# Re-chunking of the head projections from four token chunks to three, with the startup schedule, row rescale and side-step queue rewritten to match

A Trainium2 kernel in Tile, reviewed for correctness before it was run.

## The reference

~~~python
import math
import jax, jax.numpy as jnp
from jax import lax
import numpy as np
D_MODEL = 1024
BATCH = 1
SEQ = 1024
DEPTH = 1
DEC_BATCH = 8
DEC_SEQ = 8
PAST_LEN = 8192
PAGE_SIZE = 128
N_MEM = 256
D_A = 384
D_B = 384
N_XHEADS = 4
XHEAD_DIM = 64
D_X = N_XHEADS * XHEAD_DIM
D_MIX = D_A + D_B + D_X
CONV_A = 3
CONV_B = 31
SPLIT_SIZES = (D_A, D_A, D_A, D_A, D_B, D_B, D_B, D_X, D_X)
D_IN = 4 * D_A + 3 * D_B + 2 * D_X
EPS = 1e-6
kernel_name = "hybrid_shortconv_conformer_memxattn_step"
def rmsnorm(x, g):
    xf = x.astype(jnp.float32)
    out = xf * lax.rsqrt(jnp.mean(xf * xf, axis=-1, keepdims=True) + EPS)
    return (out * g.astype(jnp.float32)).astype(x.dtype)
def layernorm(x, g, b):
    xf = x.astype(jnp.float32)
    mu = jnp.mean(xf, axis=-1, keepdims=True)
    xc = xf - mu
    out = xc * lax.rsqrt(jnp.mean(xc * xc, axis=-1, keepdims=True) + EPS)
    return (out * g.astype(jnp.float32) + b.astype(jnp.float32)).astype(x.dtype)
def causal_dwconv(ctx, x, w, b):
    k = w.shape[0]
    xp = jnp.concatenate([ctx, x], axis=1)
    y = lax.conv_general_dilated(
        xp, w[:, None, :].astype(xp.dtype), window_strides=(1,), padding='VALID',
        dimension_numbers=('NWC', 'WIO', 'NWC'), feature_group_count=x.shape[-1])
    return y + b, xp[:, xp.shape[1] - (k - 1):]
def mem_kv(mem, g_mem, w_mk, w_mv):
    m = rmsnorm(mem, g_mem)
    bsz = mem.shape[0]
    k = (m @ w_mk).reshape(bsz, N_MEM, N_XHEADS, XHEAD_DIM)
    v = (m @ w_mv).reshape(bsz, N_MEM, N_XHEADS, XHEAD_DIM)
    return k, v
def cross_attn(q, k, v):
    scores = jnp.einsum('bshd,bmhd->bhsm', q, k).astype(jnp.float32) * (XHEAD_DIM ** -0.5)
    p = jax.nn.softmax(scores, axis=-1).astype(v.dtype)
    out = jnp.einsum('bhsm,bmhd->bshd', p, v)
    return out.reshape(q.shape[0], q.shape[1], D_X)
def mixer_layer(x, ctx_a, ctx_b, mk, mv, g_norm, w_in, w_conv_a, b_conv_a,
                w_conv_b, b_conv_b, ln_g, ln_b, w_out):
    bsz, slen, _ = x.shape
    h = rmsnorm(x, g_norm)
    proj = h @ w_in
    parts = []
    off = 0
    for sz in SPLIT_SIZES:
        parts.append(proj[..., off:off + sz])
        off += sz
    bg_a, cg_a, v_a, z_a, a_b, g_b, z_b, q_x, z_x = parts
    conv_a, new_ctx_a = causal_dwconv(ctx_a, cg_a * v_a, w_conv_a, b_conv_a)
    out_a = bg_a * conv_a * jax.nn.silu(z_a)
    u_b = a_b * jax.nn.sigmoid(g_b)
    conv_b, new_ctx_b = causal_dwconv(ctx_b, u_b, w_conv_b, b_conv_b)
    out_b = jax.nn.silu(layernorm(conv_b, ln_g, ln_b)) * jax.nn.silu(z_b)
    q = q_x.reshape(bsz, slen, N_XHEADS, XHEAD_DIM)
    out_x = cross_attn(q, mk, mv) * jax.nn.silu(z_x)
    mixed = jnp.concatenate([out_a, out_b, out_x], axis=-1)
    return x + mixed @ w_out, new_ctx_a, new_ctx_b
def setup_inputs(seed: int = 0) -> dict:
    key = jax.random.key(seed)
    ks = jax.random.split(key, 24)
    f32 = jnp.float32
    nrm = lambda k, shape, s: jax.random.normal(k, shape, f32) * s
    return {
        "x_prompt": nrm(ks[0], (BATCH, SEQ, D_MODEL), 1.0),
        "x_sample": nrm(ks[1], (DEC_BATCH, DEC_SEQ, D_MODEL), 1.0),
        "state_conv_a": nrm(ks[2], (DEPTH, DEC_BATCH, CONV_A - 1, D_A), 1.0),
        "state_conv_b": nrm(ks[3], (DEPTH, DEC_BATCH, CONV_B - 1, D_B), 0.5),
        "cache_mem_k": nrm(ks[4], (DEPTH, DEC_BATCH, N_MEM, N_XHEADS, XHEAD_DIM), 1.0),
        "cache_mem_v": nrm(ks[5], (DEPTH, DEC_BATCH, N_MEM, N_XHEADS, XHEAD_DIM), 1.0),
        "mem_prompt": nrm(ks[6], (BATCH, N_MEM, D_MODEL), 1.0),
        "g_norm": 1.0 + nrm(ks[7], (DEPTH, D_MODEL), 0.02),
        "w_in": nrm(ks[8], (DEPTH, D_MODEL, D_IN), D_MODEL ** -0.5),
        "w_conv_a": nrm(ks[9], (DEPTH, CONV_A, D_A), CONV_A ** -0.5),
        "b_conv_a": nrm(ks[10], (DEPTH, D_A), 0.01),
        "w_conv_b": nrm(ks[11], (DEPTH, CONV_B, D_B), CONV_B ** -0.5),
        "b_conv_b": nrm(ks[12], (DEPTH, D_B), 0.01),
        "ln_g": 1.0 + nrm(ks[13], (DEPTH, D_B), 0.02),
        "ln_b": nrm(ks[14], (DEPTH, D_B), 0.01),
        "w_out": nrm(ks[15], (DEPTH, D_MIX, D_MODEL), D_MIX ** -0.5),
        "g_mem": 1.0 + nrm(ks[16], (DEPTH, D_MODEL), 0.02),
        "w_mem_k": nrm(ks[17], (DEPTH, D_MODEL, D_X), D_MODEL ** -0.5),
        "w_mem_v": nrm(ks[18], (DEPTH, D_MODEL, D_X), D_MODEL ** -0.5),
        "g_final": 1.0 + nrm(ks[19], (D_MODEL,), 0.02),
    }
def reference(x_prompt, x_sample, state_conv_a, state_conv_b, cache_mem_k, cache_mem_v,
              mem_prompt, g_norm, w_in, w_conv_a, b_conv_a, w_conv_b, b_conv_b,
              ln_g, ln_b, w_out, g_mem, w_mem_k, w_mem_v, g_final):
    yp, ys = x_prompt, x_sample
    bsz = x_prompt.shape[0]
    pa_list, pb_list, pk_list, pv_list, sa_list, sb_list = [], [], [], [], [], []
    for l in range(DEPTH):
        params = (g_norm[l], w_in[l], w_conv_a[l], b_conv_a[l], w_conv_b[l], b_conv_b[l],
                  ln_g[l], ln_b[l], w_out[l])
        mk_p, mv_p = mem_kv(mem_prompt, g_mem[l], w_mem_k[l], w_mem_v[l])
        ctx0_a = jnp.zeros((bsz, CONV_A - 1, D_A), yp.dtype)
        ctx0_b = jnp.zeros((bsz, CONV_B - 1, D_B), yp.dtype)
        yp, pa, pb = mixer_layer(yp, ctx0_a, ctx0_b, mk_p, mv_p, *params)
        ys, sa, sb = mixer_layer(ys, state_conv_a[l], state_conv_b[l],
                                 cache_mem_k[l], cache_mem_v[l], *params)
        pa_list.append(pa); pb_list.append(pb); pk_list.append(mk_p); pv_list.append(mv_p)
        sa_list.append(sa); sb_list.append(sb)
    y_prompt = rmsnorm(yp, g_final)
    y_sample = rmsnorm(ys, g_final)
    return (y_prompt, y_sample,
            jnp.stack(pa_list), jnp.stack(pb_list), jnp.stack(pk_list), jnp.stack(pv_list),
            jnp.stack(sa_list), jnp.stack(sb_list))
_first_inputs = setup_inputs
def setup_inputs(seed=0):
    import zlib
    import numpy as np
    out = dict(_first_inputs(seed))
    spreads = {}
    factors = {'b_conv_a': 109.007,
     'b_conv_b': 8.0,
     'ln_g': 81.419,
     'ln_b': 154.649,
     'g_mem': 23.548,
     'g_final': 22.63,
     'cache_mem_k': 5.137,
     'cache_mem_v': 4.243,
     'state_conv_a': 2.947}
    for name, (base, spread) in spreads.items():
        noise = np.random.default_rng([zlib.crc32(name.encode()), seed]).standard_normal(out[name].shape)
        drawn = base * np.exp(spread * noise) if base else spread * noise
        out[name] = __import__('jax').numpy.asarray(drawn.astype(out[name].dtype))
    for name, factor in factors.items():
        out[name] = (out[name] * factor).astype(out[name].dtype)
    return out
_narrow_inputs = setup_inputs
def setup_inputs(seed=0):
    out = dict(_narrow_inputs(seed))
    wider = {'state_conv_a': 3.38, 'b_conv_a': 3.37, 'ln_g': 3.38, 'ln_b': 3.39, 'g_final': 3.18}
    for name, times in wider.items():
        mean = out[name].mean()
        out[name] = (mean + times * (out[name] - mean)).astype(out[name].dtype)
    return out
_drawn_inputs = setup_inputs
def setup_inputs(seed=0):
    import zlib
    import numpy as np
    out = dict(_drawn_inputs(seed))
    spreads = {}
    factors = {}
    for name, (base, spread) in spreads.items():
        noise = np.random.default_rng([zlib.crc32(name.encode()), seed]).standard_normal(out[name].shape)
        drawn = base * np.exp(spread * noise) if base else spread * noise
        out[name] = __import__('jax').numpy.asarray(drawn.astype(out[name].dtype))
    for name, factor in factors.items():
        out[name] = (out[name] * factor).astype(out[name].dtype)
    return out
~~~

## The kernel before

This version passed the check below.

Parts that the change does not touch are left out, as marked.

~~~python
from collections import deque
from contextlib import ExitStack
import concourse.bass as bass
import concourse.tile as tile
from concourse import mybir
from concourse._compat import with_exitstack
from concourse.masks import make_identity
F32 = mybir.dt.float32
F32R = mybir.dt.float32r
AF = mybir.ActivationFunctionType
ALU = mybir.AluOpType
AX = mybir.AxisListType
D = 1024
KT = 8
SEQ = 1024
NB = 8
NS = 64
NT = SEQ + NS
NMEM = 256
EPS = 1e-6
SCALE = 0.125
NBIG = 45
A0, A1, A2, A3, A4, A5 = 2, 9, 5, 3, 3, 1
S0, S1, S2, S3 = 4, 3, 2, 2
L0, L1, L2 = 1, 3, 2
T1, T2 = 2, 2
TAPPRI = 100
WARM = 9
HEAD = [(0, 256), (256, 256), (512, 256), (768, 320)]
REST = [(0, 384), (384, 384), (768, 320)]
NHEAD = 4
RAW = 512
@with_exitstack
def hybrid_trunk_kernel(
    ctx: ExitStack,
    tc: tile.TileContext,
    x_prompt, x_sample, state_conv_a, state_conv_b, cache_mem_k, cache_mem_v, mem_prompt,
    g_norm, w_in, w_conv_a, b_conv_a, w_conv_b, b_conv_b, ln_g, ln_b, w_out, g_mem,
    w_mem_k, w_mem_v, g_final,
    y_prompt, y_sample, nca_p, ncb_p, nmk, nmv, nca_s, ncb_s,
):
    nc = tc.nc
    S, G, T = nc.scalar, nc.gpsimd, nc.tensor
    last_v = [None]
    class Vector:
        def __getattr__(self, op):
            f = getattr(nc.vector, op)
            def call(*a, **k):
                r = f(*a, **k)
                last_v[0] = r.ins
                return r
            return call
    V = Vector()
    cst = ctx.enter_context(tc.tile_pool(name="cst", bufs=1))
    sml = ctx.enter_context(tc.tile_pool(name="sml", bufs=3))
    big = ctx.enter_context(tc.tile_pool(name="big", bufs=NBIG))
    mmp = ctx.enter_context(tc.tile_pool(name="mmp", bufs=4, space=bass.MemoryType.PSUM))
    sdp = ctx.enter_context(tc.tile_pool(name="sdp", bufs=4, space=bass.MemoryType.PSUM))
    uid = [0]
    def nm(s):
        uid[0] += 1
        return f"{s}_{uid[0]}"
    def B(s, dt=F32, cols=NT):
        return big.tile([128, cols], dt, tag="b", name=nm(s))
    def SD():
        return sdp.tile([128, 512], F32, tag="s", name=nm("sd"))
    def MM():
        return mmp.tile([128, 512], F32, tag="m", name=nm("mm"))
    def SM(s, cols):
        return sml.tile([128, cols], F32, tag=f"{s}{cols}", name=nm(s))
    pe_t, dve_t = [0.0], [0.0]
    steps, taps = deque(), deque()
    def mm(out, lhsT, rhs, start, stop, cost):
        T.matmul(out, lhsT, rhs, start=start, stop=stop)
        pe_t[0] += cost
    def mm3(out, lhs, rhs, n, first, last):
        mm(out, lhs[0], rhs[0], first, last, max(n / 2.4, 107))
    def tr(out, in_, n):
        T.transpose(out, in_, ident[:n, :n])
        pe_t[0] += 107
    def dv(ns):
        dve_t[0] += ns
    def run_taps(n):
        if not taps:
            return
        anchor = last_v[0]
        with tc.issue_after(anchor), tc.high_priority(offset=-TAPPRI):
            for _ in range(min(n, len(taps))):
                taps.popleft()()
    def taps_per(n):
        return 3 if n < NHEAD else T1 if n < 11 else T2
    def side():
        if steps:
# ... lines 94 to 96 left out
    def mk(f, *a):
        return lambda: f(*a)
    def flush_steps():
        while steps:
            side()
    epst = cst.tile([128, 1], F32, name="epst")
    warm = cst.tile([128, 1], F32, name="warm")
    ident = cst.tile([128, 128], F32, name="ident")
    graw = cst.tile([8, 128], F32, name="graw")
    gT = cst.tile([128, 16], F32, name="gT")
    prm = [cst.tile([128, 54], F32, name=f"prm{j}") for j in range(3)]
    u_s = [cst.tile([128, 334], F32, name=f"us{j}") for j in range(3)]
    s_s = [cst.tile([128, 82], F32, name=f"ss{j}") for j in range(3)]
    qblk = cst.tile([128, 2, NB, 32], F32, name="qblk")
    gf = [None]
    def rstd_chain(ss, n, mean_n, rows=128):
        y = SM("y", n)
        S.activation(y[:rows], ss, AF.Sqrt, bias=epst[:rows], scale=1.0 / mean_n)
        v = SM("v", n)
        V.tensor_scalar(v[:rows], ss, 1.0 / mean_n, EPS, ALU.mult, ALU.add)
        y0 = SM("y0", n)
        V.reciprocal(y0[:rows], y[:rows])
        t = SM("t", n)
        V.tensor_tensor(t[:rows], y0[:rows], v[:rows], ALU.mult)
        t2 = SM("t2", n)
        V.tensor_tensor(t2[:rows], t[:rows], y0[:rows], ALU.mult)
        t3 = SM("t3", n)
        V.tensor_scalar(t3[:rows], t2[:rows], -0.5, 1.5, ALU.mult, ALU.add)
        dv(800)
        return y0, t3
    hh = [None] * KT
    hl = [None] * KT
    xt = [None] * 9
    xrows = [128] * 8 + [64]
    xcols = [i * 128 for i in range(9)]
    groups = [[0, 1], [2, 3], [4, 5], [6, 7, 8]]
    def x_src(i):
        return x_prompt[0, i * 128:(i + 1) * 128, :] if i < 8 else x_sample.rearrange("b t d -> (b t) d")
    def x_load(i):
        xt[i] = xt[i] or B("x", cols=D)
        if xrows[i] < 128:
            G.memset(xt[i][xrows[i]:], 0.0)
        nc.sync.dma_start(xt[i][:xrows[i]], x_src(i))
    class Norm:
        def __init__(self, ts, rows):
            self.ts, self.rows, self.n = ts, rows, len(ts)
            self.ss = SM("ss", self.n)
            if min(rows) < 128:
                G.memset(self.ss, 1.0)
        def square(self, i):
            r = self.rows[i]
            junk = B("junk", cols=D)
            S.activation(junk[:r], self.ts[i][:r], AF.Square, accum_out=self.ss[:r, i:i + 1])
        def square_v(self, i):
            junk = B("junk", cols=D)
            V.tensor_tensor_reduce(
                junk, self.ts[i], self.ts[i], 1.0, 0.0, ALU.mult, ALU.add, self.ss[:, i:i + 1]
            )
            dv(1130)
        def chain(self):
            self.y0, self.t3 = rstd_chain(self.ss, self.n, D)
        def factor(self):
            self.f = SM("f", self.n)
            V.tensor_tensor(self.f, self.y0, self.t3, ALU.mult)
        def scale_act(self, i):
            r, t = self.rows[i], self.ts[i]
            S.activation(t[:r], t[:r], AF.Copy, scale=self.f[:r, i:i + 1])
        def scale(self, i, eng=None):
            r, t = self.rows[i], self.ts[i]
            (eng or V).tensor_scalar(t[:r], t[:r], self.y0[:r, i:i + 1], self.t3[:r, i:i + 1], ALU.mult, ALU.mult)
            if eng is None:
                dv(660)
    def x_half(i, h, q):
        if h == 0:
            xt[i] = B("x", cols=D)
        q.dma_start(xt[i][:, h * 512:h * 512 + 512], x_src(i)[:, h * 512:h * 512 + 512])
    def rescale(k):
        a, b = hh[k][:, :RAW], hl[k][:, :RAW]
        t = B("t", cols=RAW)
        V.tensor_tensor(t, a.bitcast(F32), b.bitcast(F32), ALU.add)
        V.tensor_tensor(t, t, rrow[0][:, RAW:], ALU.mult)
        S.copy(a, t)
        V.tensor_sub(b, t, a.bitcast(F32))
        dv(1900)
    def gm_T():
        ps = SD()
        T.transpose(ps[:, 0:8], graw, ident[:8, :8])
        V.tensor_copy(gT[:, 8:16], ps[:, 0:8])
    def x_T(c, k):
        x_ev(c, k, x_tr(c, k))
    def x_tr(c, k):
        off, n = HEAD[c]
        ps = SD()
        for i in groups[c]:
            o = xcols[i] - off
            tr(ps[:, o:o + 128], xt[i][:, k * 128:(k + 1) * 128], 128)
        return ps
    def x_ev(c, k, ps):
        x_ev_hi(c, k, ps)
        x_ev_lo(c, k, ps)
    def x_ev_hi(c, k, ps):
        off, n = HEAD[c]
        S.activation(hh[k][:, off:off + n], ps[:, :n], AF.Copy, scale=gT[:, k:k + 1])
    def x_ev_lo(c, k, ps):
        off, n = HEAD[c]
        V.scalar_tensor_tensor(
            hl[k][:, off:off + n], ps[:, :n], gT[:, k:k + 1],
            hh[k][:, off:off + n].bitcast(F32), ALU.mult, ALU.subtract,
        )
        dv(n / 0.96 + 130)
# ... lines 207 to 215 left out
    NCT = len(order)
    raw, whi, wlo = {}, {}, {}
    hrw, hwh, hwl = [None] * 4, [None] * 4, [None] * 4
    def hsl(k):
        return slice((k % 2) * 512, (k % 2) * 512 + 512)
    def hw_load(k, q=nc.sync):
        if k % 2 == 0:
            hrw[k // 2] = B("wr", cols=D)
        c0 = order[0][2] * 128
        q.dma_start(hrw[k // 2][:, hsl(k)], w_in[0, k * 128:(k + 1) * 128, c0:c0 + 512])
    def hw_hi(k, copy):
        if k % 2 == 0:
            hwh[k // 2] = B("wh", F32R, D)
            hwl[k // 2] = B("wl", F32R, D)
        copy(hwh[k // 2][:, hsl(k)], hrw[k // 2][:, hsl(k)])
    def hw_lo(k):
        V.tensor_sub(hwl[k // 2][:, hsl(k)], hrw[k // 2][:, hsl(k)], hwh[k // 2][:, hsl(k)].bitcast(F32))
        dv(602)
    def w_block(n, k, lo):
        if n < NHEAD:
            o = (k % 2) * 512 + n * 128
            return (hwl if lo else hwh)[k // 2][:, o:o + 128]
        return (wlo if lo else whi)[n][:, k * 128:(k + 1) * 128]
    def w_load(n):
        if n >= NCT:
            return
        c0 = order[n][2] * 128
        raw[n] = B("wr", cols=D)
        nc.sync.dma_start(
            raw[n].rearrange("p (k c) -> p k c", k=KT),
            w_in[0, :, c0:c0 + 128].rearrange("(k p) c -> p k c", p=128),
        )
    def split(dst_hi, dst_lo, src, a, b):
        S.copy(dst_hi[:, a:b], src[:, a:b])
        V.tensor_sub(dst_lo[:, a:b], src[:, a:b], dst_hi[:, a:b].bitcast(F32))
        dv((b - a) / 0.96 + 69)
    def w_hi(n, copy):
        whi[n] = B("wh", F32R, D)
        wlo[n] = B("wl", F32R, D)
        for a in (0, 512):
            copy(whi[n][:, a:a + 512], raw[n][:, a:a + 512])
    def w_lo(n):
        for a in (0, 512):
            V.tensor_sub(wlo[n][:, a:a + 512], raw[n][:, a:a + 512], whi[n][:, a:a + 512].bitcast(F32))
            dv(602)
    def w_split(n, half):
        if n >= NCT:
            return
        if half == 0:
            whi[n] = B("wh", F32R, D)
# ... lines 266 to 270 left out
    def tb(ap):
        return ap.rearrange("p (b t) -> p t b", b=NB)
    def queue_taps(j):
        w = prm[j][:, W31:W31 + 31]
        def tap(k):
            if k == 0:
                accB[j] = B("accB")
            acc = accB[j][:, :SEQ]
            src = u_p[j][:, k:k + SEQ]
            if k == 0:
                V.tensor_scalar(acc, src, w[:, 0:1], prm[j][:, BB:BB + 1], ALU.mult, ALU.add)
            else:
                V.scalar_tensor_tensor(acc, src, w[:, k:k + 1], acc, ALU.mult, ALU.add)
            dv(1200)
        reds = []
        def products(k0, nk):
            pr = B("prod", cols=D)
            p3 = pr[:, :nk * NS].rearrange("p (k i) -> p k i", i=NS)
            for k in range(nk):
                src = u_s[j][:, (k0 + k) * NB:(k0 + k) * NB + NS]
                S.activation(p3[:, k, :], src, AF.Copy, scale=w[:, k0 + k:k0 + k + 1])
            r = sml.tile([128, NS], F32, tag="red", name=nm("red"), bufs=2)
            V.reduce_sum(r, pr[:, :nk * NS].rearrange("p (k i) -> p i k", i=NS), axis=AX.X)
            dv(1000)
            reds.append(r)
        def total():
            V.scalar_tensor_tensor(
                tb(accB[j][:, SEQ:]), reds[0].rearrange("p (t b) -> p t b", b=NB), prm[j][:, BB:BB + 1],
                reds[1].rearrange("p (t b) -> p t b", b=NB), ALU.add, ALU.add,
            )
            dv(200)
        for k in range(31):
            taps.append(mk(tap, k))
            if k == 10:
                taps.append(mk(products, 0, 16))
            if k == 20:
                taps.append(mk(products, 16, 15))
        taps.append(total)
    sig = [None] * 3
    s_p = [None] * 3
    cgt = [None]
    tA = [None] * 3
    Q = [None] * 4
    aO = [None] * 2
    mh, ml = [None] * KT, [None] * KT
    ms = [None]
    def chunks(n):
        return HEAD if n < NHEAD else REST
    def pieces(ch):
        off, n = ch
        np_ = min(off + n, SEQ) - off
        return off, n, np_, n - np_
    rawc, rrow = [False], [None]
    def take(dst, ps, off, n):
        if rawc[0]:
            V.tensor_tensor(dst, ps[:, :n], rrow[0][:, RAW + off:RAW + off + n], ALU.mult)
            dv(n / 0.96 + 70)
        else:
            S.copy(dst, ps[:, :n])
    def us_new(j):
        return u_s[j][:, 240:304].rearrange("p (t b) -> p t b", b=NB)
    def ev_a(c, ps, j):
        off, n, p, s = pieces(c)
        if c[0] == 0:
            u_p[j] = B("u")
            G.memset(u_p[j][:, 0:30], 0.0)
        take(u_p[j][:, 30 + off:30 + off + p], ps, off, p)
        if s:
            S.copy(us_new(j), tb(ps[:, p:n]))
    def ev_g(c, ps, j):
        off, n, p, s = pieces(c)
        if c[0] == 0:
            sig[j] = B("sig")
        if j == 0:
            take(sig[j][:, off:off + n], ps, off, n)
            if s:
                S.activation(sig[0], sig[0], AF.Sigmoid)
                V.tensor_tensor(u_p[0][:, 30:30 + SEQ], u_p[0][:, 30:30 + SEQ], sig[0][:, :SEQ], ALU.mult)
                dv(1140)
        else:
            S.activation(sig[j][:, off:off + n], ps[:, :n], AF.Sigmoid)
            u = u_p[j][:, 30 + off:30 + off + p]
# ... lines 353 to 359 left out
    def ev_q(c, ps, j):
# ... lines 361 to 365 left out
        for i, (q, a, b) in enumerate(qs):
            S.copy(q[a, off:off + p], ps[a, :p])
            if s:
                h = 2 * j + i
                S.copy(qblk[a, j, :, h * 8:h * 8 + 8], ps[a, p:n].rearrange("p (b t) -> p b t", b=NB))
        for q, a, b in qs:
            V.tensor_sub(q[b, off:off + p], ps[a, :p], q[a, off:off + p].bitcast(F32))
# ... lines 373 to 392 left out
    def conv_a(j):
        if True:
# ... lines 395 to 398 left out
            def ssl(k):
                return s_s[j][:, k * NB:k * NB + NS].rearrange("p (t b) -> p t b", b=NB)
            V.tensor_scalar(o, s_p[j][:, 0:SEQ], ws[0], b, ALU.mult, ALU.add)
            V.tensor_scalar(os_, ssl(0), ws[0], b, ALU.mult, ALU.add)
            for k in (1, 2):
                V.scalar_tensor_tensor(o, s_p[j][:, k:k + SEQ], ws[k], o, ALU.mult, ALU.add)
                V.scalar_tensor_tensor(os_, ssl(k), ws[k], os_, ALU.mult, ALU.add)
            dv(4000)
    def ev_bg(c, ps, j):
# ... lines 408 to 411 left out
    def ev_z(c, ps, kk, src):
# ... lines 413 to 419 left out
        V.tensor_tensor(m, sz[0][:, off:off + n], m, ALU.mult)
        S.copy(mh[kk][:, off:off + p], m[:, :p])
        V.tensor_sub(ml[kk][:, off:off + p], m[:, :p], mh[kk][:, off:off + p].bitcast(F32))
        dv(2 * n / 0.96 + 140)
        if s:
            hi = ms[0][:, kk * 128:kk * 128 + 64]
            lo = ms[0][:, kk * 128 + 64:kk * 128 + 128]
            S.copy(hi, m[:, p:n])
            V.tensor_sub(lo, m[:, p:n], hi.bitcast(F32))
            dv(140)
    def evac(n, c, ps):
        kind, j, _ = order[n]
        c = chunks(n)[c]
        rawc[0] = n < NHEAD and c[0] < RAW
        if kind == "zA":
            ev_z(c, ps, j, tA[j])
        elif kind == "zB":
            ev_z(c, ps, 3 + j, accB[j])
        elif kind == "zX":
            ev_z(c, ps, 6 + j, aO[j])
        else:
            {"g": ev_g, "a": ev_a, "q": ev_q, "cg": ev_cg, "v": ev_v, "bg": ev_bg}[kind](c, ps, j)
    def pass_k(n, c, ps, p, k):
        off, N = chunks(n)[c]
        h = hl if p == 2 else hh
        mm(
            ps[:, :N], w_block(n, k, p == 1), h[k][:, off:off + N],
            p == 0 and k == 0, p == 2 and k == KT - 1, N / 2.4,
        )
    def pass_(n, c, ps, p):
        for k in range(KT):
            pass_k(n, c, ps, p, k)
            if k in (3, 7):
                side()
    def proj(n, c):
        ps = MM()
        for p in range(3):
            pass_(n, c, ps, p)
        evac(n, c, ps)
        run_taps(taps_per(n))
    stb = [None] * 2
    prw = [None]
    def load_params():
        q = nc.sync
        prow = prw[0] = B("prow", cols=384)
        G.memset(prow, 0.0)
        q.dma_start(prow[0:16, :], state_conv_a[0].rearrange("b p c -> (b p) c"))
        q.dma_start(prow[W31:W31 + 31, :], w_conv_b[0])
        q.dma_start(prow[WA:WA + 3, :], w_conv_a[0])
# ... lines 469 to 476 left out
        G.memset(qblk, 0.0)
    def params_T(j):
        ps = SD()
        cs = slice(j * 128, j * 128 + 128)
        tr(ps[:, 0:128], prw[0][:, cs], 128)
        tr(ps[:, 128:256], stb[0][:, cs], 128)
        tr(ps[:, 256:384], stb[1][:, cs], 128)
        V.tensor_copy(prm[j], ps[:, 0:54])
        V.tensor_copy(
# ... lines 486 to 499 left out
    KH, KL = [None], [None]
    def mem_load():
        for i in range(2):
            mt[i] = B("mem", cols=D)
            nc.sync.dma_start(mt[i], mem_prompt[0, i * 128:(i + 1) * 128, :])
    def mem_norm():
        n = Norm(mt, [128, 128])
        for i in range(2):
            n.square(i)
        n.chain()
        for i in range(2):
            n.scale(i)
    def mem_T(k2):
        if k2 == 0:
            for s in ("h0", "h1", "l0", "l1"):
                mT[s] = B("mT", F32R, D)
        ps = SD()
        for a in range(2):
            k = 2 * k2 + a
            for i in range(2):
                tr(ps[:, a * 256 + i * 128:a * 256 + i * 128 + 128], mt[i][:, k * 128:(k + 1) * 128], 128)
        for a in range(2):
            k = 2 * k2 + a
            hi = mT[f"h{k // 4}"][:, (k % 4) * 256:(k % 4) * 256 + 256]
            lo = mT[f"l{k // 4}"][:, (k % 4) * 256:(k % 4) * 256 + 256]
            p = ps[:, a * 256:a * 256 + 256]
            S.activation(hi, p, AF.Copy, scale=gT[:, 8 + k:9 + k])
            V.scalar_tensor_tensor(lo, p, gT[:, 8 + k:9 + k], hi.bitcast(F32), ALU.mult, ALU.subtract)
            dv(400)
    def wm_load(q):
        wm["r", q] = B("wmr", cols=D)
        r = wm["r", q].rearrange("p (a c) -> p a c", a=2)
        nc.sync.dma_start(r[:, :, 0:256], w_mem_k[0, q * 256:q * 256 + 256, :].rearrange("(a p) c -> p a c", p=128))
        nc.sync.dma_start(r[:, :, 256:512], w_mem_v[0, q * 256:q * 256 + 256, :].rearrange("(a p) c -> p a c", p=128))
    def wm_split(q, half):
        if half == 0:
# ... lines 536 to 539 left out
    def kv_mm(q, i):
        if q == 0:
            kvps[i] = SD()
        for a in range(2):
            k = 2 * q + a
            for wk, hk in (("h", "h"), ("l", "h"), ("h", "l")):
                mm(
                    kvps[i], mT[f"{hk}{k // 4}"][:, (k % 4) * 256 + i * 128:(k % 4) * 256 + i * 128 + 128],
                    wm[wk, q][:, a * 512:a * 512 + 512],
                    k == 0 and wk == "h" and hk == "h", k == KT - 1 and hk == "l", 216,
                )
    def kv_ev(i):
# ... lines 552 to 752 left out
    def ln_scale(i):
        t = lnx[i // 2][:, (i % 2) * 384:(i % 2) * 384 + 384]
        V.tensor_scalar(t, t, lst["nmu"][:, i:i + 1], lst["r"][:, i:i + 1], ALU.add, ALU.mult)
        dv(330)
    def ln_out(j, g):
        ps = SD()
        for n, i in enumerate(((0, 1, 2, 3), (4, 5, 6, 7), (8,))[g]):
            o = (i % 2) * 384 + j * 128
            tr(ps[:, n * 128:n * 128 + 128], lnx[i // 2][:, o:o + 128], 128)
        src = ps if g < 2 else ps[:, 64:128]
        n = 512 if g < 2 else NS
        S.activation(
            accB[j][:, g * 512:g * 512 + n], src, AF.Silu,
            bias=prm[j][:, LB:LB + 1], scale=prm[j][:, LG:LG + 1],
        )
    worder = [0, 1, 2, 6, 7, 3, 4, 5]
    wo_r, wo_h, wo_l = {}, {}, {}
    def wo_load(k):
        wo_r[k] = B("wor", cols=D)
        nc.sync.dma_start(wo_r[k], w_out[0, k * 128:(k + 1) * 128, :])
    def wo_split(k, half):
        if half == 0:
# ... lines 775 to 777 left out
    def out_tile(i, hook=None):
        sample = i == 8
        rows = 64 if sample else 128
        xr = xres[i]
        banks = [MM(), MM()]
        for n, k in enumerate(worder):
            if hook:
                hook(n)
            for f in range(2):
                cs = slice(f * 512, f * 512 + 512)
                if sample:
                    st = ms[0][:, k * 128:k * 128 + 128]
                    mm(banks[f], st, wo_h[k][:, cs], n == 0, False, 216)
                    mm(banks[f], st, wo_l[k][:, cs], False, n == KT - 1, 216)
                else:
                    out_mm(banks[f], i, n, k, cs)
        ss = SM("oss", 2)
        for f in range(2):
            cs = slice(f * 512, f * 512 + 512)
            if sample:
                t = B("half", cols=512)
                S.copy(t[:64], banks[f][64:128])
                V.tensor_tensor(xr[:64, cs], xr[:64, cs], t[:64], ALU.add)
            V.tensor_tensor(xr[:rows, cs], banks[f][:rows], xr[:rows, cs], ALU.add)
            junk = SD()
            S.activation(junk[:rows], xr[:rows, cs], AF.Square, accum_out=ss[:rows, f:f + 1])
        s1 = SM("os1", 1)
        V.tensor_tensor(s1[:rows], ss[:rows, 0:1], ss[:rows, 1:2], ALU.add)
        y0, t3 = rstd_chain(s1[:rows], 1, D, rows)
        dst = y_sample.rearrange("b t d -> (b t) d") if sample else y_prompt[0, i * 128:i * 128 + 128, :]
        r = SM("r", 1)
        V.tensor_tensor(r[:rows], y0[:rows], t3[:rows], ALU.mult)
        V.scalar_tensor_tensor(xr[:rows], xr[:rows], r[:rows], gf[0][:rows, :D], ALU.mult, ALU.mult)
        nc.sync.dma_start(dst, xr[:rows])
    def out_mm(bank, i, n, k, cs):
        w = cs.stop - cs.start
        a, b = mh[k][:, i * 128:i * 128 + 128], ml[k][:, i * 128:i * 128 + 128]
        mm(bank[:, :w], a, wo_h[k][:, cs], n == 0, False, w / 2.4)
        mm(bank[:, :w], b, wo_h[k][:, cs], False, False, w / 2.4)
        mm(bank[:, :w], a, wo_l[k][:, cs], False, n == KT - 1, w / 2.4)
    def out_last(i):
        xr = xres[i]
# ... lines 820 to 823 left out
        for f, cs in enumerate(parts):
            w = cs.stop - cs.start
            bank = MM()
            for n, k in enumerate(worder):
                out_mm(bank, i, n, k, cs)
            V.tensor_tensor(xr[:, cs], bank[:, :w], xr[:, cs], ALU.add)
            junk = SD()
            S.activation(junk[:, :w], xr[:, cs], AF.Square, accum_out=ss[:, f:f + 1])
            if f == 1:
                V.tensor_tensor(pre, ss[:, 0:1], ss[:, 1:2], ALU.add)
                V.tensor_scalar(pre, pre, 1.0 / D, EPS, ALU.mult, ALU.add)
            V.tensor_tensor(yg[:, cs], xr[:, cs], gf[0][:, cs], ALU.mult)
        y, v, y0, t, t3 = (SM(n, 1) for n in ("y", "v", "y0", "t", "t3"))
        S.activation(y, ss[:, 2:3], AF.Sqrt, bias=pre, scale=1.0 / D)
        V.scalar_tensor_tensor(v, ss[:, 2:3], 1.0 / D, pre, ALU.mult, ALU.add)
        V.reciprocal(y0, y)
        V.scalar_tensor_tensor(t, y0, v, y0, ALU.mult, ALU.mult)
        V.tensor_scalar(t3, t, -0.5, 1.5, ALU.mult, ALU.add)
        for cs in (slice(0, 512), slice(512, 1024)):
            V.tensor_scalar(yg[:, cs], yg[:, cs], y0, t3, ALU.mult, ALU.mult)
            nc.sync.dma_start(y_prompt[0, i * 128:i * 128 + 128, cs], yg[:, cs])
    xres = {}
    def xres_load(i):
        xres[i] = B("xres", cols=D)
        nc.sync.dma_start(xres[i][:xrows[i]], x_src(i))
    def startup():
        V.memset(epst, EPS)
        make_identity(nc, ident)
        x_half(0, 0, nc.sync)
        x_half(1, 0, nc.scalar)
        hw_load(0)
        nc.scalar.dma_start(graw, g_norm[0].rearrange("(k p) -> k p", p=128))
        hw_load(1, nc.scalar)
        S.activation(warm, epst, AF.Sqrt)
        hw_load(2)
        for i in (0, 1):
            x_half(i, 1, nc.sync)
        for k in (3, 4, 5):
            hw_load(k)
        x_load(2)
        for k in (6, 7):
            hw_load(k)
        for i in range(3, 8):
            x_load(i)
        for k in range(KT):
            hh[k] = B("hh", F32R)
            hl[k] = B("hl", F32R)
        wps = MM()
        for _ in range(WARM):
            T.matmul(wps[:, :128], ident, ident, start=True, stop=True)
        T.transpose(wps[:, 256:264], graw, ident[:8, :8])
        V.tensor_copy(gT[:, 0:8], wps[:, 256:264])
        xt[8] = B("x", cols=D)
        n0, n1, n2, n3 = (Norm([xt[i] for i in g], [xrows[i] for i in g]) for g in groups)
        rrow[0] = B("rrow", cols=2 * RAW)
        def r_bc(norm, off):
            norm.chain()
            norm.factor()
            for i in (0, 1):
                o = off + i * 128
                V.tensor_scalar(rrow[0][:, o:o + 128], ident, 0.0, norm.f[:, i:i + 1], ALU.mult, ALU.add)
            dv(500)
        def r_tr(off):
            ps = SD()
            for i in (0, 1):
                o = off + i * 128
                tr(ps[:, i * 128:i * 128 + 128], rrow[0][:, o:o + 128], 128)
            return ps
        def r_cp(off, ps):
            S.copy(rrow[0][:, RAW + off:RAW + off + 256], ps[:, :256])
        banks = [SD() for _ in range(4)]
        def x0_tr(k, i):
            tr(banks[k][:, i * 128:i * 128 + 128], xt[i][:, k * 128:(k + 1) * 128], 128)
        for i in (0, 1):
            for k in range(4):
                x0_tr(k, i)
        acc = [MM() for _ in range(NHEAD)]
        def p(k, j):
            for n in range(NHEAD):
                pass_k(n, 0, acc[n], j, k)
        def hi(k):
            x_ev_hi(0, k, banks[k])
        def lo(k):
            x_ev_lo(0, k, banks[k])
        hw_hi(0, G.tensor_copy)
        hi(0)
        hi(1)
        hw_hi(1, S.copy)
        lo(0)
        lo(1)
        hw_lo(0)
        p(0, 0)
        hi(2)
        hi(3)
        hw_hi(2, S.copy)
        hw_lo(1)
        lo(2)
        p(1, 0)
        lo(3)
        p(0, 1)
        p(0, 2)
        hw_lo(2)
        p(2, 0)
        x_load(8)
        mem_load()
        load_params()
        nc.sync.dma_start(graw, g_mem[0].rearrange("(k p) -> k p", p=128))
        w_load(NHEAD)
        n0.square(0)
        hw_hi(3, S.copy)
        banks += [SD() for _ in range(4)]
        for i in (0, 1):
            for k in range(4, 8):
                x0_tr(k, i)
        p(1, 1)
        p(1, 2)
        for k in range(4, 8):
            hi(k)
        hw_lo(3)
        for k in range(4, 8):
            lo(k)
        t1 = []
        for k in range(3, KT):
            if k > 3:
                hw_hi(k, S.copy)
                hw_lo(k)
            p(k, 0)
            p(k - 1, 1)
            p(k - 1, 2)
            if k == 5:
                n0.square(1)
                r_bc(n0, 0)
            if k == 6:
                rps = r_tr(0)
                t1 += [x_tr(1, 0), x_tr(1, 1)]
        r_cp(0, rps)
        x_ev_hi(1, 0, t1[0])
        x_ev_hi(1, 1, t1[1])
        for n in range(NHEAD):
            for j in (1, 2):
                pass_k(n, 0, acc[n], j, KT - 1)
            evac(n, 0, acc[n])
        t1 += [x_tr(1, 2), x_tr(1, 3)]
        acc = [MM() for _ in range(NHEAD)]
        for k in range(KT):
            if k > 1:
                x_ev_hi(1, k, t1[k])
            x_ev_lo(1, k, t1[k])
            for n in range(NHEAD):
                pass_k(n, 1, acc[n], 0, k)
            if k + 4 < KT:
                t1.append(x_tr(1, k + 4))
        n1.square(0)
        n1.square(1)
        r_bc(n1, 256)
        n2.square(0)
        n2.square(1)
        n2.chain()
        n2.factor()
        n2.scale_act(0)
        n2.scale(1)
        for n in range(NHEAD):
            pass_(n, 1, acc[n], 1)
        rps = r_tr(256)
        r_cp(256, rps)
        steps.extend([None, None])
        for k in range(KT):
            steps.append(mk(x_T, 2, k))
        for i in range(3):
            n3.square(i)
        for n in range(NHEAD):
            pass_(n, 1, acc[n], 2)
            evac(n, 1, acc[n])
        flush_steps()
        n3.chain()
        n3.scale(0)
        n3.scale(1)
        n3.scale(2)
    if True:
        with tc.manual_schedule():
            startup()
        for k in range(KT):
            steps.append(mk(x_T, 3, k))
        for k in range(KT):
            steps += [mk(rescale, k), None]
        for n in range(NHEAD):
            proj(n, 2)
        w_load(NHEAD + 1)
        for h in range(2):
            steps.append(mk(w_split, NHEAD, h))
        steps.append(mem_norm)
        for j in range(3):
            steps += [mk(params_T, j), None]
        steps.append(gm_T)
        for n in (0, 3, 1, 2):
            proj(n, 3)
        flush_steps()
        for n in range(NHEAD, NCT):
            w_load(n + 2)
            kind, j, _ = order[n]
            if n == NHEAD:
                for q in range(2):
                    wm_load(q)
                for k in range(4):
                    steps += [mk(mem_T, k), None, None]
                for q in range(4):
                    for h in range(2):
                        steps += [mk(wm_split, q, h), None]
                    steps += [None] * 4
                    for i in range(2):
                        steps += [mk(kv_mm, q, i), None, None]
                    if q < 2:
                        steps.append(mk(wm_load, q + 2))
                steps += [mk(kv_ev, 0), mk(kv_ev, 1)] + [None] * 6 + [mk(k_T, 0), mk(k_T, 1)]
            if n == 10:
                flush_steps()
            if n == 11:
                c_load(0, 0)
                NO = [None]
                steps += NO * A0
                steps += [mk(at_scores, 0)] + NO * A1 + [mk(at_norm, 0)] + NO * A2
                for i in range(8):
                    nxt = i < 7
                    steps += ([mk(at_scores, i + 1)] if nxt else []) + NO * A3
                    steps += [mk(at_T, i)] + NO * A4
                    steps += ([mk(at_norm, i + 1)] if nxt else []) + [mk(at_pv, i)] + NO * A5
            if n == 12:
                c_load(0, 1)
            if n == 14:
                for g in range(2):
                    if g == 1:
                        steps.append(mk(c_load, 1, 0))
                        steps.append(mk(c_load, 1, 1))
                        steps += [None] * 12
                    for bp in range(2):
                        for p in range(2):
                            steps.append(mk(sa_T, g, bp, p))
                            steps.append(None)
                    steps.append(mk(sa_scores, g))
                    steps += [None] * S0
                    steps.append(mk(sa_norm, g))
                    steps += [None] * S1
                    steps.append(mk(sa_pT, g))
                    steps += [None] * S2
                    steps.append(mk(sa_pv, g))
                    steps += [None] * S3
                    steps.append(mk(sa_out, g))
            if n == 17:
                ms[0] = B("ms", F32R, D)
                steps.append(st_out)
            if n == 19:
                run_taps(1000)
# ... lines 1076 to 1081 left out
                for g in range(3):
                    for i in ((0, 1, 2, 3), (4, 5, 6, 7), (8,))[g]:
                        steps.append(mk(ln_scale, i))
                    for j in range(3):
                        steps += [None] * L2 + [mk(ln_out, j, g)]
            if n == 22:
                flush_steps()
                gf[0] = B("gf", cols=D)
                nc.sync.dma_start(gf[0], g_final.partition_broadcast(128))
                wo_load(worder[0])
                wo_load(worder[1])
# ... lines 1093 to 1097 left out
            for c in range(3):
                proj(n, c)
                if c < 2:
                    w_split(n + 1, c)
        flush_steps()
        def hook(n):
            for m in ((2, 3) if n == 0 else (n + 3,)):
                if m < KT:
                    if worder[m] not in wo_r:
                        wo_load(worder[m])
# ... lines 1108 to 1114 left out
        for n, i in enumerate(seq):
            if n + 2 < 9 and seq[n + 2] not in xres:
                xres_load(seq[n + 2])
            if n == 8:
                out_last(i)
            else:
                out_tile(i, hook if n == 0 else None)
_INS = [
# ... lines 1123 to 1126 left out
_OUTS = [
# ... lines 1128 to 1131 left out
def kernel(**inputs):
# ... lines 1133 to 1139 left out
    for name in _INS:
        a = _np.ascontiguousarray(inputs[name])
        arrays[f"in_{name}_dram"] = a
        args.append(nc.dram_tensor(f"in_{name}_dram", a.shape, _mybir.dt.from_np(a.dtype), kind="ExternalInput").ap())
    for i, (shape, dtype) in enumerate(_OUTS):
        dt = _mybir.dt.from_np(_np.dtype(dtype))
        args.append(nc.dram_tensor(f"out_{i}_dram", shape, dt, kind="ExternalOutput").ap())
# ... lines 1147 to 1151 left out
~~~

## The change

The first four projection columns are to run over three token chunks of 256, 384 and 448 instead of four, so that fewer and longer matmuls cover the same 1088 tokens. The first two chunks stay on raw x and are corrected by a broadcast row of rstd factors, so `RAW` grows to 640. The startup loop becomes one regular loop over k with passes 0, 2 and 1 per k. The hi+lo sum of the later rescale moves to GpSimd to relieve VectorE, and the remaining side steps are packed into the one head round left after startup.

~~~diff
--- before.py
+++ after.py
@@ -24,13 +24,13 @@
 S0, S1, S2, S3 = 4, 3, 2, 2
 L0, L1, L2 = 1, 3, 2
 T1, T2 = 2, 2
 TAPPRI = 100
-WARM = 9
-HEAD = [(0, 256), (256, 256), (512, 256), (768, 320)]
+WARM = 8
+HEAD = [(0, 256), (256, 384), (640, 448)]
 REST = [(0, 384), (384, 384), (768, 320)]
 NHEAD = 4
-RAW = 512
+RAW = 640
 @with_exitstack
 def hybrid_trunk_kernel(
     ctx: ExitStack,
     tc: tile.TileContext,
@@ -128,16 +128,16 @@
     hl = [None] * KT
     xt = [None] * 9
     xrows = [128] * 8 + [64]
     xcols = [i * 128 for i in range(9)]
-    groups = [[0, 1], [2, 3], [4, 5], [6, 7, 8]]
+    groups = [[0, 1], [2, 3, 4], [5, 6, 7, 8]]
     def x_src(i):
         return x_prompt[0, i * 128:(i + 1) * 128, :] if i < 8 else x_sample.rearrange("b t d -> (b t) d")
-    def x_load(i):
+    def x_load(i, q=nc.sync):
         xt[i] = xt[i] or B("x", cols=D)
         if xrows[i] < 128:
             G.memset(xt[i][xrows[i]:], 0.0)
-        nc.sync.dma_start(xt[i][:xrows[i]], x_src(i))
+        q.dma_start(xt[i][:xrows[i]], x_src(i))
     class Norm:
         def __init__(self, ts, rows):
             self.ts, self.rows, self.n = ts, rows, len(ts)
             self.ss = SM("ss", self.n)
@@ -165,20 +165,18 @@
             r, t = self.rows[i], self.ts[i]
             (eng or V).tensor_scalar(t[:r], t[:r], self.y0[:r, i:i + 1], self.t3[:r, i:i + 1], ALU.mult, ALU.mult)
             if eng is None:
                 dv(660)
-    def x_half(i, h, q):
-        if h == 0:
-            xt[i] = B("x", cols=D)
-        q.dma_start(xt[i][:, h * 512:h * 512 + 512], x_src(i)[:, h * 512:h * 512 + 512])
+    rs = {}
+    def rescale_sum(k):
+        rs[k] = B("t", cols=RAW)
+        G.tensor_tensor(rs[k], hh[k][:, :RAW].bitcast(F32), hl[k][:, :RAW].bitcast(F32), ALU.add)
     def rescale(k):
-        a, b = hh[k][:, :RAW], hl[k][:, :RAW]
-        t = B("t", cols=RAW)
-        V.tensor_tensor(t, a.bitcast(F32), b.bitcast(F32), ALU.add)
-        V.tensor_tensor(t, t, rrow[0][:, RAW:], ALU.mult)
+        a, b, t = hh[k][:, :RAW], hl[k][:, :RAW], rs[k]
+        V.tensor_tensor(t, t, rrow[0], ALU.mult)
         S.copy(a, t)
         V.tensor_sub(b, t, a.bitcast(F32))
-        dv(1900)
+        dv(1500)
     def gm_T():
         ps = SD()
         T.transpose(ps[:, 0:8], graw, ident[:8, :8])
         V.tensor_copy(gT[:, 8:16], ps[:, 0:8])
@@ -322,9 +320,9 @@
         return off, n, np_, n - np_
     rawc, rrow = [False], [None]
     def take(dst, ps, off, n):
         if rawc[0]:
-            V.tensor_tensor(dst, ps[:, :n], rrow[0][:, RAW + off:RAW + off + n], ALU.mult)
+            V.tensor_tensor(dst, ps[:, :n], rrow[0][:, off:off + n], ALU.mult)
             dv(n / 0.96 + 70)
         else:
             S.copy(dst, ps[:, :n])
     def us_new(j):
@@ -438,14 +436,14 @@
         elif kind == "zX":
             ev_z(c, ps, 6 + j, aO[j])
         else:
             {"g": ev_g, "a": ev_a, "q": ev_q, "cg": ev_cg, "v": ev_v, "bg": ev_bg}[kind](c, ps, j)
-    def pass_k(n, c, ps, p, k):
+    def pass_k(n, c, ps, p, k, last=2):
         off, N = chunks(n)[c]
         h = hl if p == 2 else hh
         mm(
             ps[:, :N], w_block(n, k, p == 1), h[k][:, off:off + N],
-            p == 0 and k == 0, p == 2 and k == KT - 1, N / 2.4,
+            p == 0 and k == 0, p == last and k == KT - 1, N / 2.4,
         )
     def pass_(n, c, ps, p):
         for k in range(KT):
             pass_k(n, c, ps, p, k)
@@ -848,23 +846,21 @@
         nc.sync.dma_start(xres[i][:xrows[i]], x_src(i))
     def startup():
         V.memset(epst, EPS)
         make_identity(nc, ident)
-        x_half(0, 0, nc.sync)
-        x_half(1, 0, nc.scalar)
+        x_load(0)
+        x_load(1, nc.scalar)
         hw_load(0)
         nc.scalar.dma_start(graw, g_norm[0].rearrange("(k p) -> k p", p=128))
-        hw_load(1, nc.scalar)
         S.activation(warm, epst, AF.Sqrt)
-        hw_load(2)
-        for i in (0, 1):
-            x_half(i, 1, nc.sync)
-        for k in (3, 4, 5):
+        for k in range(1, 5):
             hw_load(k)
         x_load(2)
-        for k in (6, 7):
+        for k in (5, 6):
             hw_load(k)
-        for i in range(3, 8):
+        x_load(3)
+        hw_load(7)
+        for i in range(4, 8):
             x_load(i)
         for k in range(KT):
             hh[k] = B("hh", F32R)
             hl[k] = B("hl", F32R)
@@ -873,96 +869,82 @@
             T.matmul(wps[:, :128], ident, ident, start=True, stop=True)
         T.transpose(wps[:, 256:264], graw, ident[:8, :8])
         V.tensor_copy(gT[:, 0:8], wps[:, 256:264])
         xt[8] = B("x", cols=D)
-        n0, n1, n2, n3 = (Norm([xt[i] for i in g], [xrows[i] for i in g]) for g in groups)
-        rrow[0] = B("rrow", cols=2 * RAW)
+        n0, n1, n2 = (Norm([xt[i] for i in g], [xrows[i] for i in g]) for g in groups)
+        rrow[0] = B("rrow", cols=RAW)
+        fb = B("fb", cols=RAW)
         def r_bc(norm, off):
             norm.chain()
             norm.factor()
-            for i in (0, 1):
+            for i in range(norm.n):
                 o = off + i * 128
-                V.tensor_scalar(rrow[0][:, o:o + 128], ident, 0.0, norm.f[:, i:i + 1], ALU.mult, ALU.add)
-            dv(500)
-        def r_tr(off):
+                V.tensor_scalar(fb[:, o:o + 128], ident, 0.0, norm.f[:, i:i + 1], ALU.mult, ALU.add)
+        def r_tr(c):
+            off, n = HEAD[c]
             ps = SD()
-            for i in (0, 1):
-                o = off + i * 128
-                tr(ps[:, i * 128:i * 128 + 128], rrow[0][:, o:o + 128], 128)
-            return ps
-        def r_cp(off, ps):
-            S.copy(rrow[0][:, RAW + off:RAW + off + 256], ps[:, :256])
-        banks = [SD() for _ in range(4)]
+            for o in range(0, n, 128):
+                tr(ps[:, o:o + 128], fb[:, off + o:off + o + 128], 128)
+            S.copy(rrow[0][:, off:off + n], ps[:, :n])
+        t0 = [SD() for _ in range(4)]
         def x0_tr(k, i):
-            tr(banks[k][:, i * 128:i * 128 + 128], xt[i][:, k * 128:(k + 1) * 128], 128)
+            tr(t0[k][:, i * 128:i * 128 + 128], xt[i][:, k * 128:(k + 1) * 128], 128)
+        def hi(k):
+            x_ev_hi(0, k, t0[k])
+        def lo(k):
+            x_ev_lo(0, k, t0[k])
         for i in (0, 1):
             for k in range(4):
                 x0_tr(k, i)
         acc = [MM() for _ in range(NHEAD)]
-        def p(k, j):
+        t1 = []
+        for k in range(KT):
+            if k == 0:
+                hw_hi(0, G.tensor_copy)
+                hi(0)
+                hi(1)
+            else:
+                hw_hi(k, S.copy)
+            if k < 4:
+                if k > 1:
+                    hi(k)
+                lo(k)
+            hw_lo(k)
             for n in range(NHEAD):
-                pass_k(n, 0, acc[n], j, k)
-        def hi(k):
-            x_ev_hi(0, k, banks[k])
-        def lo(k):
-            x_ev_lo(0, k, banks[k])
-        hw_hi(0, G.tensor_copy)
-        hi(0)
-        hi(1)
-        hw_hi(1, S.copy)
-        lo(0)
-        lo(1)
-        hw_lo(0)
-        p(0, 0)
-        hi(2)
-        hi(3)
-        hw_hi(2, S.copy)
-        hw_lo(1)
-        lo(2)
-        p(1, 0)
-        lo(3)
-        p(0, 1)
-        p(0, 2)
-        hw_lo(2)
-        p(2, 0)
-        x_load(8)
-        mem_load()
-        load_params()
-        nc.sync.dma_start(graw, g_mem[0].rearrange("(k p) -> k p", p=128))
-        w_load(NHEAD)
-        n0.square(0)
-        hw_hi(3, S.copy)
-        banks += [SD() for _ in range(4)]
-        for i in (0, 1):
-            for k in range(4, 8):
-                x0_tr(k, i)
-        p(1, 1)
-        p(1, 2)
-        for k in range(4, 8):
-            hi(k)
-        hw_lo(3)
-        for k in range(4, 8):
-            lo(k)
-        t1 = []
-        for k in range(3, KT):
-            if k > 3:
-                hw_hi(k, S.copy)
-                hw_lo(k)
-            p(k, 0)
-            p(k - 1, 1)
-            p(k - 1, 2)
+                pass_k(n, 0, acc[n], 0, k)
+            if k < KT - 1:
+                for j in (2, 1):
+                    for n in range(NHEAD):
+                        pass_k(n, 0, acc[n], j, k)
+            if k in (1, 2):
+                for m in (2 * k + 2, 2 * k + 3):
+                    t0.append(SD())
+                    x0_tr(m, 0)
+                    x0_tr(m, 1)
+            if k in (2, 3):
+                for m in (2 * k, 2 * k + 1):
+                    hi(m)
+                    lo(m)
+            if k == 1:
+                x_load(8)
+                mem_load()
+                load_params()
+                nc.sync.dma_start(graw, g_mem[0].rearrange("(k p) -> k p", p=128))
+                w_load(NHEAD)
+            if k in (3, 4):
+                n0.square(k - 3)
             if k == 5:
-                n0.square(1)
                 r_bc(n0, 0)
             if k == 6:
-                rps = r_tr(0)
+                r_tr(0)
+                n1.square(0)
                 t1 += [x_tr(1, 0), x_tr(1, 1)]
-        r_cp(0, rps)
-        x_ev_hi(1, 0, t1[0])
-        x_ev_hi(1, 1, t1[1])
+        n1.square(1)
+        for k in (0, 1):
+            x_ev_hi(1, k, t1[k])
         for n in range(NHEAD):
-            for j in (1, 2):
-                pass_k(n, 0, acc[n], j, KT - 1)
+            for j in (2, 1):
+                pass_k(n, 0, acc[n], j, KT - 1, 1)
             evac(n, 0, acc[n])
         t1 += [x_tr(1, 2), x_tr(1, 3)]
         acc = [MM() for _ in range(NHEAD)]
         for k in range(KT):
@@ -972,52 +954,42 @@
             for n in range(NHEAD):
                 pass_k(n, 1, acc[n], 0, k)
             if k + 4 < KT:
                 t1.append(x_tr(1, k + 4))
-        n1.square(0)
-        n1.square(1)
-        r_bc(n1, 256)
-        n2.square(0)
-        n2.square(1)
+        n1.square(2)
+        r_bc(n1, HEAD[1][0])
+        for i in range(4):
+            n2.square(i)
         n2.chain()
         n2.factor()
         n2.scale_act(0)
         n2.scale(1)
+        n2.scale(3)
+        n2.scale_act(2)
         for n in range(NHEAD):
             pass_(n, 1, acc[n], 1)
-        rps = r_tr(256)
-        r_cp(256, rps)
-        steps.extend([None, None])
+        r_tr(1)
         for k in range(KT):
             steps.append(mk(x_T, 2, k))
-        for i in range(3):
-            n3.square(i)
         for n in range(NHEAD):
             pass_(n, 1, acc[n], 2)
             evac(n, 1, acc[n])
         flush_steps()
-        n3.chain()
-        n3.scale(0)
-        n3.scale(1)
-        n3.scale(2)
     if True:
         with tc.manual_schedule():
             startup()
+        w_load(NHEAD + 1)
+        rescale_sum(0)
         for k in range(KT):
-            steps.append(mk(x_T, 3, k))
-        for k in range(KT):
-            steps += [mk(rescale, k), None]
-        for n in range(NHEAD):
-            proj(n, 2)
-        w_load(NHEAD + 1)
+            steps += [mk(rescale_sum, k + 1) if k < 7 else None, mk(rescale, k)]
         for h in range(2):
             steps.append(mk(w_split, NHEAD, h))
         steps.append(mem_norm)
         for j in range(3):
-            steps += [mk(params_T, j), None]
+            steps.append(mk(params_T, j))
         steps.append(gm_T)
         for n in (0, 3, 1, 2):
-            proj(n, 3)
+            proj(n, 2)
         flush_steps()
         for n in range(NHEAD, NCT):
             w_load(n + 2)
             kind, j, _ = order[n]
~~~

## The check

The check is the build for the chip, then a run in the instruction-level simulator with its race detector on. The run must end, and the outputs must be finite and agree with the reference within bounds. The ways it can end:

A. it passes
B. a data race: two accesses to the same memory (SBUF, PSUM or DRAM) that nothing orders, a PSUM bank conflict among them
C. a semaphore race: a wait that different increments can meet, or an increment or clear that is not ordered with a wait and can change what the wait sees
D. deadlock or hang: instructions wait on each other for ever, whether the build finds the cycle, the simulator stops, or the run times out
E. NaN or inf turns up in an output or on the way
F. wrong values: finite, but they differ from the reference by more than the check allows
G. a read of memory that was never written or still holds another tile's data, or an access out of bounds
H. the build refuses the kernel: no space, an operand or instruction that the hardware rules do not allow, or a check of the builder such as low-precision accumulation
I. the chip stops the program with an error

## The review, before the run

**Chunk geometry: safe.** 256+384+448 = 1088 = `NT`. Group 2 transposes tiles 5 to 8 into columns 0..511 of one bank and reads 448. `rawc` is true for offsets 0 and 256 and false for 640. `rrow` and `fb` are 640 wide and are filled over 0..255 and 256..639.

**Accumulation flags: safe.** For chunk 0, start falls on p=0, k=0. The k=7 calls pass `last=1`, so stop falls on the final j=1 matmul. Chunk 1 still ends on p=2.

**Norms: safe.** n2 has four members, and `scale_act(0)`, `scale(1)`, `scale(3)` and `scale_act(2)` cover all of them. Its `ss` is preset to 1.0 for the 64-row tile. n1 squares its three members before `r_bc`.

**SBUF slots: about 44 of 45 "b" slots** are live at the chunk 0 evacuation, counting u×3, sig, `fb` and `rrow`. The four-column and `f3` tags add about 9×3×32 = 864 bytes per partition. That probably fits, but the total is not visible.

**PSUM slots (4 SD).** At k=1, t0[4] and t0[5] reuse slots 0 and 1, already read. At k=2, t0[6] reuses slot 2. t0[7] is written before `hi(3)`/`lo(3)` and before `hi(4)`/`lo(4)` in program order. With each engine in its own order this only stalls TensorE, because those reads depend on earlier transposes. It would be a deadlock only if the manual schedule allocates in one global order.

**Rescale: safe.** `rescale_sum(k+1)` is traced before `rescale(k)`. It touches columns 0..639, while chunk 2 reads 640..1087. `flush_steps()` runs before column 4.

**Side-step queue against the taps: the least trusted place.** Each `proj` makes 3 passes × 2 `side()` calls = 6 pops. The new queue holds 16 rescale entries, 2 `w_split`, `mem_norm`, 3 `params_T` and `gm_T`, which is 23 in all. `params_T(0)` is the 20th entry.

The order is `for n in (0, 3, 1, 2): proj(n, 2)`.
- `proj(0,2)` pops entries 1–6.
- `proj(3,2)` pops entries 7–12.
- `proj(1,2)` pops entries 13–18.
- `proj(2,2)` pops the rest, including `params_T(0)`.

Column 3 is g0. Its last chunk finishes u_p[0], and that is the natural place for `queue_taps(0)`. The call is in omitted lines, but `return 3 if n < NHEAD` in `taps_per` shows taps are meant to run in the head round. `proj(3,2)` then calls `run_taps(3)` straight after `evac`.

Tap 0 is `V.tensor_scalar(acc, src, w[:, 0:1], prm[j][:, BB:BB + 1], ...)`, where w is a slice of `prm[0]`. The only visible writer of `prm[0]` is `V.tensor_copy(prm[j], ps[:, 0:54])` in `params_T`, traced two projections later. Six taps (three after n=3, three after n=1) precede it.

Dependencies follow trace order, so the later copy becomes a write-after-read. `issue_after` and the lowered priority cannot turn it into a read-after-write. The taps read a constant tile that nothing has written.

In the old code `proj(n, 2)` drained exactly 24 entries. Then `proj(0,3)` popped up to `params_T(1)`, and `proj(3,3)` popped `params_T(2)` before its evacuation. All parameters were therefore traced before the first tap. Removing one head round removed that order.

The history columns of `u_s[0]`, which `params_T` appears to fill, are less exposed. Their `products` steps come only after tap 10, past the head.

The fault could also surface as NaN in `accB`, or as a slot cycle at build, since the first write follows the first read.

A 9%, B 2%, C 1%, D 15%, E 15%, F 4%, G 46%, H 7%, I 1%.

Forecast: G.

## The result

The version read memory that it had not written, or went out of bounds.

~~~text
RuntimeError: Attempt to read data for sbuf tensor prm0_75 (id: 11) accessed memory that's uninitialized
~~~

## The repair

A later version passed the same check. Against the failing version:

~~~diff
--- before.py
+++ after.py
@@ -973,24 +973,25 @@
         for n in range(NHEAD):
             pass_(n, 1, acc[n], 2)
             evac(n, 1, acc[n])
         flush_steps()
     if True:
         with tc.manual_schedule():
             startup()
         w_load(NHEAD + 1)
         rescale_sum(0)
+        steps.append(mk(params_T, 0))
         for k in range(KT):
             steps += [mk(rescale_sum, k + 1) if k < 7 else None, mk(rescale, k)]
         for h in range(2):
             steps.append(mk(w_split, NHEAD, h))
         steps.append(mem_norm)
-        for j in range(3):
+        for j in (1, 2):
             steps.append(mk(params_T, j))
         steps.append(gm_T)
         for n in (0, 3, 1, 2):
             proj(n, 2)
         flush_steps()
         for n in range(NHEAD, NCT):
             w_load(n + 2)
             kind, j, _ = order[n]
             if n == NHEAD:
~~~

## Which parts matter

Each of these was run through the same check:

- only the part of the repair at lines 982 to 982 (from `for k in range(KT):`) of the failing version: passed the check
- only the part of the repair at lines 987 to 987 (from `for j in range(3):`) of the failing version: was refused by the build ("  line 1119, in kernel: with _tile.TileContext(nc) as tc:")

## Why

The fault is in the order of the side-step queue after `startup()`. `params_T(0)` is queued too late, so the first taps of column group 0 are traced before anything writes `prm[0]`.

**Pops per projection.** `proj` runs three passes, and `pass_` calls `side()` at `k in (3, 7)`. That makes six calls per `proj`, each taken to pop one entry (part of `side()` is left out above).

**The failing queue.**
- Entries 1–16 are the `rescale_sum` and `rescale` pairs, counting the one `None`.
- Entries 17–18 are `w_split`, and entry 19 is `mem_norm`.
- Entries 20–22 are `params_T(0)`, `params_T(1)` and `params_T(2)`, and entry 23 is `gm_T`.

The only head round after `startup()` is `for n in (0, 3, 1, 2): proj(n, 2)`. It pops entries 1–6, 7–12, 13–18 and then 19–23. So `params_T(0)` is traced inside the fourth projection.

**The early readers.** `hw_load` takes 512 adjacent columns of `w_in` for the four head columns. With the split sizes, this fits a0, a1, a2, g0, which makes column 3 the gate of group 0. Its last chunk ends at token 1088, so `ev_g` completes `u_p[0]` there. The call to `queue_taps(0)` is in lines left out.

`run_taps(taps_per(n))` then traces three taps after `proj(3,2)` and three more after `proj(1,2)`. Each tap reads `prm[0]`: tap 0 uses `w[:, 0:1]` and `prm[j][:, BB:BB + 1]`. The visible writer is `V.tensor_copy(prm[j], ps[:, 0:54])` in `params_T`. Since dependencies follow trace order, that copy becomes a write after the reads of those six taps, and the reads wait for no write. The simulator stops with `sbuf tensor prm0_75 ... uninitialized`.

**Why the old version passed.** It had two head rounds after `startup()`. The first, `proj(n, 2)` four times, drained exactly 24 entries: 8 `x_T` and 16 for `rescale`. The parameters were queued after that. `proj(0,3)` reached `params_T(1)`, and `proj(3,3)` reached `params_T(2)` before its evacuation queued any taps. Merging the rounds put the rescales and the parameters in one queue, rescales first.

**The repair.** `steps.append(mk(params_T, 0))` ahead of the rescale loop makes it entry 1, popped in the first pass of `proj(0,2)`. The write of `prm[0]` is then traced before any tap and the taps truly depend on it. This is a cure, not a silenced check. Alone, this line passed, so it is sufficient.

The change to `for j in (1, 2):` only drops the second, repeated `params_T(0)`. It is not part of the cure. Alone, it removes the only call of `params_T(0)`, and the build refused it with a message that points at the `with _tile.TileContext(nc) as tc:` line. The reason text is not shown, but a tile that is read and never written would fit.

`params_T(1)` and `params_T(2)` can stay late. They are entries 21 and 22 of the repaired queue and are popped in `proj(2,2)`, so both are traced before columns 4 and up are projected.

**Not settled.** The message names the tile but not the instruction or the column, so tap 0 as the first reader rests on the trace. The rest of the change (chunk sizes, `RAW`, startup order, GpSimd sums) is untouched by the repair and passed with it.

## On a chip

It would very likely do harm on a chip: the first six taps of group 0 would use whatever bytes lay in `prm[0]` as weights and bias, giving wrong `accB[0]` and, through the layernorm across channels, a wrong prompt output. The copy is ordered after those reads by dependency, so timing could not rescue it. This rests on the code; no chip run is shown.

## The review in hindsight

The review named both the letter and the cause. What decided it was counting the queue entries against the pops: "`params_T(0)` is the 20th entry", while `proj(3,2)` pops only up to entry 12 before `run_taps(3)`. It then recounted the old version and found that `proj(3,3)` reached `params_T(2)` before its evacuation. This showed that the change had removed an order that used to hold.

It also closed the tempting escape: `issue_after` and a lower priority cannot turn a read traced early into a read after the write.

"Column 3 is g0" was stated flatly although the table `order` is left out. The 512 adjacent columns in `hw_load`, set against the split sizes, support it.

Its other worries, SBUF room and the reuse of `t0[7]`'s bank at startup, are answered by the repaired version, which passed with that code unchanged.

## What to carry to other kernels

When side work is fed from a queue at a fixed number of pops per stage, removing or merging a stage can move later entries past their consumers. Number the entries, count the pops before each consumer, and check that each producer is traced before its first reader. Where dependencies are taken from trace order, a producer traced after its reader is only a write-after-read, and a later flush or a priority hint does not repair it. A constant tile with a single writer deserves this count first.
